# A change to a kernel

A Trainium2 kernel in raw Bass. Each change is traced through the code before it is run; then its result is given, and at the end why.

## The inputs

From the reference program:

~~~python
D_MODEL = 1024
BATCH = 1
SEQ = 128
DEPTH = 2
DEC_BATCH = 1
DEC_SEQ = 128
PAST_LEN = 128
GRID_W = 64
N_EVEN = (DEPTH + 1) // 2
N_ODD = DEPTH // 2
A_W = D_MODEL // 2
DH_A = 64
H_A = A_W // DH_A
NA_KH = 8
NA_KW = 16
QCB = 16
KCB = 32
NCB = GRID_W // QCB
B_W = D_MODEL // 2
DK = 128
DV = 128
H_B = B_W // DK
CONV_K = 3
CHUNK = 64
MIX_W = A_W + B_W
IN_COLS = 3 * A_W + 4 * B_W + 4 * H_B
POOL_WINDOWS = (2, 4, 8, 16)
POOL_G = D_MODEL // len(POOL_WINDOWS)
D_FF = 7 * D_MODEL // 2
N_EXP = 8
TOP_K = 2
EPS = 1e-6
NEG_INF = -1e30
kernel_name = 'hybrid_diffusion_prefix_step'
_drawn_inputs = setup_inputs
def setup_inputs(seed: int = 0) -> dict:
    key = jax.random.key(seed)
    keys = iter(jax.random.split(key, 40))
    def nrm(shape, scale):
        return jax.random.normal(next(keys), shape, jnp.float32) * scale
    d = D_MODEL
    dt = jnp.exp(jax.random.uniform(next(keys), (N_EVEN, 2, H_B), jnp.float32, math.log(1e-3), math.log(1e-1)))
    a_log = jnp.log(jax.random.uniform(next(keys), (N_EVEN, 2, H_B), jnp.float32, 1.0, 16.0))
    return {
        'x_prompt': nrm((BATCH, SEQ, d), 1.0),
        'x_sample': nrm((DEC_BATCH, DEC_SEQ, d), 1.0),
        'cache_k_ctx': nrm((DEC_BATCH, N_EVEN, PAST_LEN, H_A, DH_A), 1.0),
        'cache_v_ctx': nrm((DEC_BATCH, N_EVEN, PAST_LEN, H_A, DH_A), 1.0),
        'state_delta': nrm((DEC_BATCH, N_EVEN, 2, H_B, DK, DV), 0.1),
        'c': nrm((DEC_BATCH, d), 1.0),
        'c_ctx': nrm((d,), 1.0),
        'w_mod': nrm((DEPTH, d, 6 * d), 0.5 * d ** -0.5),
        'b_mod': nrm((DEPTH, 6 * d), 0.02),
        'norm_g': 1.0 + nrm((DEPTH, 2, d), 0.1),
        'final_g': 1.0 + nrm((d,), 0.1),
        'w_in': nrm((N_EVEN, d, IN_COLS), d ** -0.5),
        'conv_w': nrm((N_EVEN, CONV_K, 3 * B_W), CONV_K ** -0.5),
        'a_log': a_log,
        'dt_bias': dt + jnp.log(-jnp.expm1(-dt)),
        'rpb': nrm((N_EVEN, H_A, 2 * NA_KH - 1, 2 * NA_KW - 1), 0.1),
        'o_gain': 1.0 + nrm((N_EVEN, DV), 0.1),
        'w_out': nrm((N_EVEN, MIX_W, d), MIX_W ** -0.5),
        'ffn_gate': nrm((N_EVEN, d, D_FF), d ** -0.5),
        'ffn_up': nrm((N_EVEN, d, D_FF), d ** -0.5),
        'ffn_down': nrm((N_EVEN, D_FF, d), D_FF ** -0.5),
        'pool_w': nrm((N_ODD, len(POOL_WINDOWS), POOL_G, POOL_G), POOL_G ** -0.5),
        'pool_scale': 1.0 + nrm((N_ODD, d), 0.1),
        'w_router': nrm((N_ODD, d, N_EXP), d ** -0.5),
        'moe_gate': nrm((N_ODD, N_EXP, d, D_FF), d ** -0.5),
        'moe_up': nrm((N_ODD, N_EXP, d, D_FF), d ** -0.5),
        'moe_down': nrm((N_ODD, N_EXP, D_FF, d), D_FF ** -0.5),
    }
def setup_inputs(seed=0):
    import zlib
    import numpy as np
    out = dict(_drawn_inputs(seed))
    spreads = {}
    factors = {'rpb': 32.299, 'o_gain': 3.639, 'cache_k_ctx': 3.035}
    for name, (base, spread) in spreads.items():
        noise = np.random.default_rng([zlib.crc32(name.encode()), seed]).standard_normal(out[name].shape)
        drawn = base * np.exp(spread * noise) if base else spread * noise
        out[name] = __import__('jax').numpy.asarray(drawn.astype(out[name].dtype))
    for name, factor in factors.items():
        out[name] = (out[name] * factor).astype(out[name].dtype)
    return out
~~~

## The kernel

This version passes the check below. Parts that the changes do not touch are left out, as marked.

~~~python
from contextlib import ExitStack
import concourse.bass as bass
from concourse import mybir
F32 = mybir.dt.float32
R32 = mybir.dt.float32r
I32 = mybir.dt.int32
U32 = mybir.dt.uint32
BF16 = mybir.dt.bfloat16
ALU = mybir.AluOpType
ACT = mybir.ActivationFunctionType
AX = mybir.AxisListType
P = 128
D = 1024
KT = D // P
NB = 2
H_A, DH_A, A_W = 8, 64, 512
H_B, DK, B_W = 4, 128, 512
GRID_W = 64
# ... lines 19 to 23 left out
N_EXP = 8
# ... lines 25 to 28 left out
RAW = 6
SPLIT = 3
LEVELS = 7
MOD_FIRST = 4
MOD_WIN = 6
MOD_FFN = MOD_FIRST + MOD_WIN
WIN = 2 * MOD_FIRST
WOUT = WIN + 14 + 2 * MOD_WIN
FFN = WOUT + 4
FFN_CHUNK = 6 + 4
MOE = FFN + 4 + 4 + FFN_CHUNK * (NC - 1) + 2
UNROLL = 3
UNITS_E = 6 * NC
assert MOD_FFN + 2 * NC == 24 and (NC - 1) % UNROLL == 0
assert FFN_CHUNK * UNROLL % RAW == 0 and MOE % RAW == 0 and UNITS_E % RAW == 0
WIN_ORDER = (("b", 3), ("b", 4), ("b", 5), ("aq", 0), ("ak", 1), ("av", 2), ("z", 6))
SEMS = """LT_saved L_beta L_masked L_turned ab_saved ab_turned acc_added acc_zeroed act_step attnT_saved
attn_masked attn_turned band_ready band_scaled beta_ready bias_loaded bias_masked cache_loaded
cols_saved consts_ready conv_done conv_mid conv_sum counts_turned csil_ready csplit_ready ct_ready
decay_ready diag_ready diff_ready dve_step egc_ready finalg_loaded g_ready gates_saved gates_turned
# ... lines 49 to 57 stand in the diff
weights_used x1_tmp x_loaded x_updated xg_hi xg_lo xn_ready xn_turned xx_saved xx_turned yT_hi
yT_lo y_hi y_lo y_ready y_stored y_turned yb_ready yp_ready yss_ready ystd_ready z_gained zr_ready""".split()
def win_unit(i, h=0):
# ... lines 61 to 63 left out
def ffn_unit(u):
    return FFN + 8 + FFN_CHUNK * u
def rep(ap, axis, n):
    shape = list(ap.shape)
    shape.insert(axis, n)
    return ap.unsqueeze(axis).broadcast_to(shape)
def build(nc, x_prompt, x_sample, cache_k, cache_v, state0, c, c_ctx, w_mod, b_mod, norm_g, final_g,
# ... lines 71 to 74 left out
    with top:
# ... lines 76 to 78 left out
        raw_full = [top.enter_context(nc.semaphore(f"raw_full{i}")) for i in range(RAW)]
        ps = top.enter_context(nc.psum_tensor("ps", [P, 8, 512], F32))
# ... lines 81 to 84 left out
        ident = sbuf(top, "ident", [P])
        ones = sbuf(top, "ones", [P])
        eps = sbuf(top, "eps", [1])
# ... lines 88 to 105 left out
        tri = sbuf(mixer, "tri", [4, P])
        lev = sbuf(mixer, "lev", [LEVELS, 2, P], BF16)
        b_ch = sbuf(mixer, "b_ch", [12, 256])
        R = sbuf(mixer, "R", [16, P])
# ... lines 110 to 114 left out
        bias = sbuf(mixer, "bias", [H_A, P])
# ... lines 116 to 122 left out
        sm = sbuf(mixer, "sm", [24, 16])
# ... lines 124 to 135 left out
        T = [sbuf(work, f"T{i}", [16, P]) for i in range(7)]
        work.close()
        decay, attn, LT, CTa, X, XT, M1 = T
# ... lines 139 to 141 left out
        diag = sbuf(tail, "diag", [4, 4, P])
# ... lines 143 to 175 left out
        finalg = diag[:, 0:2].rearrange("p a k n -> p (a k n)")
# ... lines 177 to 179 left out
        def load(sp, n, k, src, first=False):
            if not first:
                sp.wait_ge(s["lo_ready"], n - RAW + 1)
            sp.dma_start(raw[:, k % RAW], src).then_inc(raw_full[k % RAW], 16)
        def split_hi(act, n, k, turn):
            act.wait_ge(raw_full[k % RAW], 16 * turn)
            act.wait_ge(s["weights_used"], n + 1)
            nc.scalar.activation(w_hi[:, k % SPLIT], raw[:, k % RAW], ACT.Copy).then_inc(s["hi_ready"], 1)
        def split_lo(dve, n, k):
            dve.wait_ge(s["hi_ready"], n + 1)
            nc.vector.tensor_tensor(w_lo[:, k % SPLIT], raw[:, k % RAW], w_hi[:, k % SPLIT].bitcast(F32),
                                    ALU.subtract).then_inc(s["lo_ready"], 1)
# ... lines 192 to 195 left out
        def multiply(pe, n, k, xh, xl, kt0, banks, start, stop):
            pe.wait_ge(s["lo_ready"], n + 1)
            for i, (b, bank) in enumerate(banks):
                cut = slice(b * P, b * P + P)
# ... lines 200 to 277 left out
        def _(pool):
            steps = [0]
            def step(ins):
                steps[0] += 1
                ins.then_inc(s["pool_step"], 1)
                pool.wait_ge(s["pool_step"], steps[0])
# ... lines 284 to 290 left out
            nc.gpsimd.tensor_tensor(fold[:, :], ident[:, 0:2], ident[:, 2:4], ALU.add).then_inc(s["consts_ready"], 1)
# ... lines 292 to 296 left out
            pool.sem_inc(s["tri_ready"], 1)
            step(nc.gpsimd.memset(rev[:, :], 0.0))
            for r in range(NROW):
                cut = slice(r * GRID_W, (r + 1) * GRID_W)
                keep(rev[cut, cut], [[1, GRID_W]], 1 - GRID_W, 1, fill=1.0, op=ALU.not_equal)
            step(nc.gpsimd.memset(lev[:, :, :, :], 0.0))
            for l in range(LEVELS):
                h = 1 << l
                v = lev[:, l].rearrange("p d (b r) -> p d b r", r=2 * h)
# ... lines 306 to 313 left out
            for r in range(NROW):
                v = bias[r * GRID_W:(r + 1) * GRID_W].rearrange("p h (r c) -> p (h r) c", r=NROW)
# ... lines 316 to 319 left out
            pool.wait_ge(s["g_ready"], 1)
            pool.wait_ge(s["mod_cols_saved"], MOD_FFN)
            nc.gpsimd.tensor_copy(attn[:, :, :], rep(sm[:, 8], 2, P)).then_inc(s["grep_ready"], 1)
# ... lines 323 to 350 stand in the diff
                    nc.gpsimd.tensor_tensor(ct[:, 8 * b:8 * b + 8].rearrange("p (d h) n -> p d h n", d=2),
                                            LT[:, 8 * b:8 * b + 8].rearrange("p (d h) n -> p d h n", d=2),
                                            rep(lev[:, l], 2, H_B), ALU.mult).then_inc(s["ct_ready"], 1)
            pool.wait_ge(s["m1_turned"], 20)
            pool.wait_ge(s["kdf_ready"], 1)
            pool.wait_ge(s["ktok_saved"], 1)
            for d in range(2):
                nc.gpsimd.tensor_tensor(CTa[:, 4 * d:4 * d + 4], b_ch[:, 8:10].rearrange("p a (c n) -> p (a c) n", n=P),
                                        rep(sm[:, 13, 4 * d:4 * d + 4], 2, P), ALU.mult).then_inc(s["kd_ready"], 1)
# ... lines 360 to 362 left out
            def gates(i):
                pool.wait_ge(s["mod_cols_saved"], (MOD_FFN, MOD_FFN + 1, MOD_FFN + NC, MOD_FFN + NC)[i])
                if i == 2:
                    pool.wait_ge(s["pgate_ready"], 1)
                gate = pgate if i == 2 else mcol[:, i // 2, 24 * (i % 2) + 16:24 * (i % 2) + 24]
                if i:
                    pool.wait_ge(s["gates_turned"], i)
                for b in range(NB):
                    for h in range(2):
                        nc.gpsimd.tensor_tensor(diag[:, 2 * b + h], rep(ident[:, :], 1, 4),
                                                rep(gate[:, 4 * h:4 * h + 4, b], 2, P), ALU.mult)\
                            .then_inc(s["diag_ready"], 1)
# ... lines 375 to 393 left out
        def _(act):
            steps = [0]
            def step(ins):
                steps[0] += 1
                ins.then_inc(s["act_step"], 1)
                act.wait_ge(s["act_step"], steps[0])
            def fetch(dst, src, name):
                act.dma_start(dst, src).then_inc(s[name], 16)
# ... lines 402 to 419 left out
            def copy_row(n, m, j, bank):
                act.wait_ge(s["weights_used"], used(n))
                nc.scalar.activation(m[0:4, j], ps[0:4, bank, :], ACT.Copy).then_inc(s["mod_rows_copied"], 1)
            def norm(i):
# ... lines 424 to 432 left out
                nc.scalar.activation(std[:, :], var[:, :], ACT.Sqrt).then_inc(s["std_ready"], 1)
            def modulate(m, i, hTf, hTh=None):
                for b in range(NB):
                    act.wait_ge(s["xn_turned"], 2 * m + b + 1)
                    for t in range(4, KT):
                        last = nc.scalar.activation(hTf[:, t, b * P:b * P + P], ps[:, 4 + 2 * b + t // 4, (t % 4) * P:(t % 4 + 1) * P],
                                                    ACT.Identity, scale=scp[:, i, t, b:b + 1],
                                                    bias=mcol[:, i // 2, 24 * (i % 2) + t, b:b + 1])
# ... lines 441 to 456 left out
            def copy_proj(i):
# ... lines 458 to 468 left out
                nc.scalar.activation(out, src, ACT.Copy, scale=scale).then_inc(s["proj_saved"], 1)
# ... lines 470 to 487 left out
            nc.scalar.activation(sm[:, 4], sm[:, 3], ACT.Ln, bias=1.0).then_inc(s["softplus_l"], 1)
            def conv_tmp(t):
                return (LT if t < 8 else CTa)[:, 2 * (t % 8):2 * (t % 8) + 2]
            act.wait_ge(s["mod_cols_saved"], MOD_FFN)
            for t in range(12):
                nc.scalar.activation(conv_tmp(t), b_ch[:, t], ACT.Identity, scale=conv_cols[:, 1, t:t + 1])\
                    .then_inc(s["conv_mid"], 1)
            act.wait_ge(s["k_turned"], 1)
            nc.scalar.activation(kcT[:, :, :], ps[:, 4].rearrange("p (a n) -> p a n", n=P), ACT.Copy).then_inc(s["k_saved"], 1)
            nc.scalar.activation(kc[:, :], ps[:, 5], ACT.Copy).then_inc(s["k_saved"], 1)
# ... lines 498 to 500 left out
            for j in range(3):
                act.wait_ge(s["conv_sum"], 12 + 4 * j + 4)
                nc.scalar.activation(b_ch[:, 4 * j:4 * j + 4], (LT[:, 8 * j:8 * j + 8] if j < 2 else CTa[:, 0:8])
# ... lines 504 to 507 left out
            nc.scalar.activation(R.rearrange("p (a c) n -> p a (c n)", c=2), b_ch[:, 0:8], ACT.Square).then_inc(s["sq_ready"], 1)
            act.wait_ge(s["gc_saved"], 1)
            nc.scalar.activation(sm[:, 12], sm[:, 10], ACT.Exp).then_inc(s["egc_ready"], 1)
# ... lines 511 to 516 stand in the diff
            for b in range(NB):
                act.wait_ge(s["diff_ready"], b + 1)
                nc.scalar.activation(decay[:, 8 * b:8 * b + 8], decay[:, 8 * b:8 * b + 8], ACT.Exp, scale=-1.0)\
                    .then_inc(s["decay_ready"], 1)
            for i in range(3):
# ... lines 522 to 536 stand in the diff
                    nc.scalar.activation(M1[:, 4 * g:4 * g + 4].rearrange("p a n -> p (a n)"), ps[:, g], ACT.Copy)\
                        .then_inc(s["m1_saved"], 1)
            for g in range(4):
                act.wait_ge(s["vnew_turned"], g + 1)
                nc.scalar.activation(M1[:, 4 * g:4 * g + 4].rearrange("p a n -> p (a n)"), ps[:, g], ACT.Copy)\
                    .then_inc(s["vnew_saved"], 1)
            act.wait_ge(s["o_b_turned"], 2)
            nc.scalar.activation(y[:, 0, 512:1024], ps[:, 4], ACT.Copy).then_inc(s["ob0_ready"], 1)
            act.wait_ge(s["state_turned"], 1)
            nc.scalar.activation(CTa[:, 8:16].rearrange("p (a c) n -> p a (c n)", c=4), ps[:, 0:2, :], ACT.Copy)\
# ... lines 547 to 550 left out
            nc.scalar.activation(sm[:, 16, 0:8], sm[:, 15, 0:8], ACT.Sqrt).then_inc(s["ystd_ready"], 1)
            def save_gate(i):
                act.wait_ge(s["gates_turned"], i + 1)
                if i:
                    act.wait_ge(s["x_updated"], i)
                nc.scalar.activation(gate_bc.rearrange("p b (h n) -> p (b h) n", n=512), ps[:, 0:4, :], ACT.Copy)\
                    .then_inc(s["gates_saved"], 1)
            act.wait_ge(s["y_turned"], 2)
            act.wait_ge(s["state_stored"], 48)
# ... lines 560 to 566 stand in the diff
            modulate(1, 1, hTf1, hTh1)
            def ffn_split(n, k, turn, count):
                for i in range(count):
                    split_hi(act, n + i, k + i, turn + (k + i) // RAW + 1)
# ... lines 571 to 574 left out
            def ffn_boundary(n, k, turn, c):
                ffn_split(n, k, turn, 3)
                for b in range(NB):
                    act.wait_ge(s["h_turned"], NB * c + b + 1)
                    nc.scalar.activation(hcTh[:, :, b * P:b * P + P], ps[:, 2 * b, :].rearrange("p (t n) -> p t n", n=P),
# ... lines 580 to 586 stand in the diff
                for u in range(UNROLL):
                    k = ffn_unit(u)
                    n = k + FFN_CHUNK * UNROLL * r
                    turn = FFN_CHUNK * UNROLL // RAW * r
                    ffn_split(n, k, turn, 2)
                    copy_row(n - 1, m41, 1, 1)
                    ffn_split(n + 2, k + 2, turn, 2)
                    ffn_silu(n + 1)
                    ffn_split(n + 4, k + 4, turn, 2)
                    ffn_boundary(n + 6, k + 6, turn, UNROLL * r + u + 1)
            ffn_split(MOE - 2, MOE - 2, 0, 2)
            copy_row(MOE - 3, m41, 1, 1)
            save_gate(1)
            norm(2)
            fetch(poolw[:, :, :], pool_w[0].rearrange("g (t p) n -> p (g t) n", p=P), "poolw_loaded")
            save_gate(2)
# ... lines 603 to 610 stand in the diff
            act.wait_ge(s["route_dd"], 1)
            nc.scalar.activation(rt[:, 5, :, 1:2], rt[:, 5, :, 0:1], ACT.Exp).then_inc(s["route_exp"], 1)
            def save_gathered(q, cnt):
                act.wait_ge(s["gathered_hi"], cnt)
                nc.scalar.activation(hTh1[:, :, q * P:q * P + P].rearrange("p (a c) n -> p a c n", c=4),
                                     ps[:, 6:8, :].rearrange("p a (c n) -> p a c n", n=P), ACT.Copy).then_inc(s["xg_hi"], 1)
            def save_result(n_last):
                act.wait_ge(s["weights_used"], used(n_last))
                nc.scalar.activation(yh.rearrange("p (a n) -> p a n", n=512), ps[:, 2:4, :], ACT.Copy).then_inc(s["y_hi"], 1)
            def expert(n0, turn0, hbase, q, j):
                def save_hidden(cnt):
                    act.wait_ge(s["h_turned"], cnt + 1)
                    nc.scalar.activation(hcTh[:, :, 0:P], ps[:, 4, :].rearrange("p (t n) -> p t n", n=P), ACT.Copy)\
# ... lines 624 to 627 left out
                def chunk(cc, peeled):
                    m = n0 + 6 * cc - 2
                    for k in range(6):
# ... lines 631 to 634 left out
                        split_hi(act, m + k, 4 + k, turn0 + cc + (4 + k) // RAW)
                        if k == 3:
                            gate_silu(m + 1)
                for k in range(4):
                    split_hi(act, n0 + k, k, turn0 + 1)
# ... lines 640 to 645 left out
                    chunk(cc, 0)
                split_hi(act, n0 + UNITS_E - 2, 4, turn0 + NC)
                save_hidden(hbase + NC - 1)
# ... lines 649 to 654 stand in the diff
                with act.Fori(0, N_EXP // 2) as e2:
                    for q in range(2):
                        j = p * N_EXP + e2 * 2 + q
                        expert(MOE + UNITS_E * j, MOE // RAW + NC * j, NB * NC + NC * j, q, j)
# ... lines 659 to 661 left out
        def _(dve):
            steps = [0]
            VT = nc.vector.tensor_tensor
            def step(ins):
                steps[0] += 1
                ins.then_inc(s["dve_step"], 1)
                dve.wait_ge(s["dve_step"], steps[0])
# ... lines 669 to 681 left out
            def save_cols(count, bank, f, chunks=1):
                dve.wait_ge(s["mod_cols_turned"], count + 1)
                VT(mcol_all[:, bass.ds(4 * f, 4 * chunks), :],
                   ps[:, bank, 0:8 * chunks].rearrange("p (k b) -> p k b", b=NB),
                   rep(flat(bcol)[:, bass.ds(4 * f, 4 * chunks)], 2, NB), ALU.add).then_inc(s["mod_cols_saved"], 1)
            def scales(i, saved):
                dve.wait_ge(s["mod_cols_saved"], saved)
# ... lines 689 to 744 left out
            nc.vector.scalar_tensor_tensor(col(8).rearrange("p (b n) -> p b n", b=NB), col(7).rearrange("p (b n) -> p b n", b=NB),
                                           -1.0, rep(sm[:, 5, 0:8], 1, NB), ALU.mult, ALU.mult).then_inc(s["g_ready"], 1)
# ... lines 747 to 762 left out
            for b in range(NB):
                dve.wait_ge(s["gcrow_turned"], b + 1)
                for d in range(2):
                    cut = slice(8 * b + 4 * d, 8 * b + 4 * d + 4)
                    last = VT(decay[:, cut], ps[:, 6 + d].rearrange("p (h n) -> p h n", n=P),
                              rep(sm[:, 10, cut], 2, P), ALU.subtract)
                step(last)
                nc.vector.tensor_scalar(decay[:, 8 * b:8 * b + 8], decay[:, 8 * b:8 * b + 8], 0.0, None, ALU.max)\
                    .then_inc(s["diff_ready"], 1)
            PR = (X[:, 0:8], X[:, 8:16], XT[:, 0:8])
            mx = sm[:, 18:21].rearrange("p a (c n) -> p (a c) n", n=8)
            den = sm[:, 21:23].rearrange("p a (c n) -> p (a c) n", n=8)
            dve.wait_ge(s["bias_masked"], 1)
            for i in range(3):
                dve.wait_ge(s["scores_turned"], i + 1)
                nc.vector.tensor_reduce(mx[:, i], ps[:, 2 * i:2 * i + 2, :].rearrange("p a (c n) -> p (a c) n", n=P),
                                        AX.X, ALU.max).then_inc(s["mx_ready"], 1)
            dve.wait_ge(s["mx_ready"], 3)
            step(VT(mx[:, 3], mx[:, 1], mx[:, 2], ALU.max))
# ... lines 782 to 793 stand in the diff
                    last = VT(y[:, b, 0:512].rearrange("p (a r n) -> p a r n", r=2, n=DH_A)[:, :, par],
# ... lines 795 to 811 stand in the diff
            dve.wait_ge(s["egc_ready"], 1)
            for d in range(2):
                last = VT(R[:, 8 + 4 * d:12 + 4 * d], bank(6 + d), rep(sm[:, 12, 8 + 4 * d:12 + 4 * d], 2, P), ALU.mult)
            step(last)
            for d in range(2):
# ... lines 817 to 835 stand in the diff
                VT(XT[:, cut], rep(ident[:, :], 1, 4), XT[:, cut], ALU.subtract).then_inc(s["xx_saved"], 1)
            with dve.Fori(0, LEVELS - 1) as l:
                dve.wait_ge(s["xx_saved"], 4 * l + 4)
                for g in range(4):
                    cut = slice(4 * g, 4 * g + 4)
# ... lines 841 to 846 stand in the diff
            step(last)
            yb1 = y[:, 1, 512:1024].rearrange("p (h n) -> p h n", n=P)
            step(VT(yb1, bank(5), R[:, 0:4], ALU.add))
            step(VT(yb1, yb1, R[:, 4:8], ALU.add))
            dve.wait_ge(s["ob0_ready"], 1)
            for b in range(NB):
                yb = y[:, b, 512:1024].rearrange("p (h n) -> p h n", n=P)
                last = VT(R[:, 8 + 4 * b:12 + 4 * b], yb, yb, ALU.mult)
            step(last)
            step(nc.vector.tensor_reduce(sm[:, 14, 0:8], R[:, 8:16], AX.X, ALU.add))
            nc.vector.tensor_scalar(sm[:, 15, 0:8], sm[:, 14, 0:8], 1.0 / DK, EPS, ALU.mult, ALU.add).then_inc(s["yss_ready"], 1)
            dve.wait_ge(s["ystd_ready"], 1)
            dve.wait_ge(s["z_gained"], 1)
            step(nc.vector.reciprocal(sm[:, 17, 0:8], sm[:, 16, 0:8]))
            for b in range(NB):
                yb = y[:, b, 512:1024].rearrange("p (h n) -> p h n", n=P)
                last = VT(yb, yb, rep(sm[:, 17, 4 * b:4 * b + 4], 2, P), ALU.mult)
            step(last)
            VT(y[:, :, 512:1024], y[:, :, 512:1024], z[:, :, :], ALU.mult).then_inc(s["yb_ready"], 1)
            for b in range(NB):
# ... lines 867 to 873 stand in the diff
            def update(i, n_last):
                dve.wait_ge(s["gates_saved"], i + 1)
                if n_last is not None:
# ... lines 877 to 884 left out
            update(0, FFN - 1)
            norm(1)
            modulate(1, 1, hTf1, hTh1, hTl1)
            def ffn_lo(n, k, count):
                for i in range(count):
                    split_lo(dve, n + i, k + i)
# ... lines 891 to 895 left out
            def ffn_boundary(n, k, c, first=False):
                ffn_lo(n, k, 2)
                if not first:
                    save_cols(MOD_FFN + c - 1, 1, MOD_FFN + 2 * (c - 1), 2)
                for b in range(NB):
                    dve.wait_ge(s["hc_hi"], NB * c + b + 1)
# ... lines 902 to 908 stand in the diff
                for u in range(UNROLL):
                    k = ffn_unit(u)
                    n = k + FFN_CHUNK * UNROLL * r
                    ffn_lo(n, k, 6)
                    ffn_hidden(n + 3, UNROLL * r + u + 1)
                    ffn_boundary(n + 6, k + 6, UNROLL * r + u + 1)
            ffn_lo(MOE - 2, MOE - 2, 2)
# ... lines 916 to 919 left out
            VT(pgate[:, :, :], mcol[:, 1, 16:24], rep(pscale_cols, 2, NB), ALU.mult).then_inc(s["pgate_ready"], 1)
            dve.wait_ge(s["counts_turned"], 1)
            step(nc.vector.reciprocal(tmp[:, 0], ps[:, 3]))
            step(VT(flat(band), flat(band), tmp[:, 0], ALU.mult))
            VT(band[:, :, :], band[:, :, :], rep(ident[:, :], 1, 4), ALU.subtract).then_inc(s["band_scaled"], 1)
            norm(2)
            for b in range(NB):
                dve.wait_ge(s["pooled"], b + 1)
                VT(hTf1[:, :, b * P:b * P + P], ps[:, 2 * b:2 * b + 2, :].rearrange("p a (c n) -> p (a c) n", n=P),
                   rep(scp[:, 2, :, b], 2, P), ALU.mult).then_inc(s["yp_ready"], 1)
# ... lines 930 to 933 left out
            dve.wait_ge(s["logits_turned"], 1)
# ... lines 935 to 947 left out
            dve.sem_inc(s["mask_ready"], 1)
# ... lines 949 to 956 left out
            dve.wait_ge(s["pos_turned"], 1)
            step(nc.vector.scalar_tensor_tensor(rt[:, 11].rearrange("p b e -> p (b e)"), ps[:, 1, 0:16], 1.0,
                                                rt[:, 7].rearrange("p b e -> p (b e)"), ALU.add, ALU.mult))
            for q in range(NB):
                cut = slice(N_EXP * q, N_EXP * q + N_EXP)
# ... lines 962 to 1039 left out
            dve.wait_ge(s["gates_saved"], 4)
# ... lines 1041 to 1045 left out
            dve.wait_ge(s["finalg_loaded"], 16)
# ... lines 1047 to 1050 left out
        def _(pe):
            MM = nc.tensor.matmul
            def turn(out, src, n=P):
                return nc.tensor.transpose(out, src, ident[0:n, 0:n])
            pe.sem_inc(s["weights_used"], SPLIT)
            pe.wait_ge(s["consts_ready"], 1)
            pe.wait_ge(s["rows_loaded"], 96)
            turn(ps[:, 7, 0:92], rowsA[0:92, :], 92).then_inc(s["rows_turned"], 1)
            turn(ps[:, 6, 128:224], rowsB[0:96, :], 96).then_inc(s["rows_turned"], 1)
# ... lines 1060 to 1067 left out
            def mod_cols(m, slots, bank):
# ... lines 1069 to 1072 left out
                last.then_inc(s["mod_cols_turned"], 1)
# ... lines 1074 to 1080 left out
            for f in range(MOD_FIRST + 1):
                if f < MOD_FIRST:
                    if f == 3:
                        pe.wait_ge(s["mod_rows_copied"], 1)
                    mod_product(mod_unit(f), mod_unit(f), csp, f % 3)
                if f:
                    pe.wait_ge(s["mod_rows_copied"], f)
                    if f >= 2:
                        pe.wait_ge(s["mod_cols_saved"], f - 1)
# ... lines 1090 to 1097 left out
            for i, (kind, _) in enumerate(WIN_ORDER):
# ... lines 1099 to 1101 left out
                if i >= 2:
                    pe.wait_ge(s["proj_saved"], i - 1)
# ... lines 1104 to 1123 left out
                if i:
                    pe.wait_ge(s["mod_rows_copied"], f)
                if i < MOD_WIN:
                    mod_product(mod_unit(f), mod_unit(f), csp, 2)
                if i:
                    pe.wait_ge(s["mod_cols_saved"], f - 1)
                    mod_cols(m4, [(f - 1) % 3], 3)
            pe.wait_ge(s["proj_saved"], 7)
            pe.wait_ge(s["mod_cols_saved"], MOD_FFN)
# ... lines 1133 to 1139 left out
            pe.wait_ge(s["tri_ready"], 1)
# ... lines 1141 to 1144 left out
            MM(ps[:, 6, 16:32], ones[:, :], sm[:, 8], start=True, stop=True).then_inc(s["gc_turned"], 1)
            def scores(q_blk, kT, k0, bank0, biased):
                if biased:
                    for par in range(2):
                        MM(ps[:, bank0 + par, :], rev[:, :], bias.rearrange("p (a r) n -> p r a n", r=2)[:, par], start=True, stop=False)
                for a in range(4):
                    for par in range(2):
                        rowsl = slice(64 * par, 64 * par + 64)
# ... lines 1153 to 1162 left out
            for b in range(NB):
                if b:
                    pe.wait_ge(s["diff_ready"], b)
# ... lines 1166 to 1171 stand in the diff
            for i in range(3):
# ... lines 1173 to 1179 stand in the diff
                    cut = slice(h * DH_A, h * DH_A + DH_A)
                    last = MM(ps[:, b, cut], PT[b][:, at], vA[:, b, cut], start=True, stop=b == 0)
# ... lines 1182 to 1200 stand in the diff
            last.then_inc(s["v_turned"], 1)
            for h in range(H_B):
                last = turn(ps[:, 6, h * P:h * P + P], tile(1, h, 0))
            last.then_inc(s["ktok_turned"], 1)
            pe.wait_ge(s["ktok_saved"], 1)
            for d in range(2):
# ... lines 1207 to 1220 stand in the diff
                for half in range(2):
                    l = 2 * r + half
                    ct = (CTa, decay)[half]
                    def m1(g):
# ... lines 1225 to 1227 left out
                        for i in range(4 * g, 4 * g + 4):
                            last = MM(ps[:, g, (i % 4) * P:(i % 4 + 1) * P], ct[:, i], X[:, i], start=True, stop=True)
                        last.then_inc(s["m1_turned"], 1)
                    def xx(g):
                        pe.wait_ge(s["m1_saved"], 4 * l + g + 1)
                        pe.wait_ge(s["xx_saved"], 4 * l + g + 3)
                        for i in range(4 * g, 4 * g + 4):
                            cut = slice((i % 4) * P, (i % 4 + 1) * P)
                            MM(ps[:, 4 + 2 * (g % 2), cut], XT[:, i], M1[:, i], start=True, stop=True)
                            last = MM(ps[:, 5 + 2 * (g % 2), cut], M1[:, i], XT[:, i], start=True, stop=True)
# ... lines 1238 to 1261 left out
            last.then_inc(s["qs_turned"], 1)
# ... lines 1263 to 1276 left out
            def gates(i):
                for q in range(4):
                    pe.wait_ge(s["diag_ready"], 4 * i + q + 1)
                    last = MM(ps[:, q, :], ones[:, :], diag[:, q].rearrange("p a n -> p (a n)"), start=True, stop=True)
                last.then_inc(s["gates_turned"], 1)
# ... lines 1282 to 1284 left out
            pe.wait_ge(s["gates_saved"], 1)
# ... lines 1286 to 1294 left out
            def ffn_boundary(n, k, c, first=False):
# ... lines 1296 to 1303 left out
                if not first:
                    pe.wait_ge(s["mod_cols_saved"], MOD_FFN + c)
# ... lines 1306 to 1312 left out
            with pe.Fori(0, (NC - 1) // UNROLL) as r:
                for u in range(UNROLL):
# ... lines 1315 to 1319 left out
                    pe.wait_ge(s["mod_rows_copied"], MOD_FFN + 2 * c)
# ... lines 1321 to 1323 left out
            pe.wait_ge(s["mod_rows_copied"], 24)
            pe.wait_ge(s["hc_lo"], NB * NC)
            gates(1)
            ffn_down_proj(MOE - 2, MOE - 2, stop=True)
            pe.wait_ge(s["gates_saved"], 2)
            mod_cols(m41, (0, 1), 1)
            pe.wait_ge(s["band_ready"], 1)
            MM(ps[:, 3, :], ones[:, :], flat(band), start=True, stop=True).then_inc(s["counts_turned"], 1)
            pe.wait_ge(s["band_scaled"], 1)
            for b in range(NB):
# ... lines 1334 to 1337 left out
                last.then_inc(s["pooled"], 1)
            pe.wait_ge(s["poolw_loaded"], 16)
# ... lines 1340 to 1342 left out
                    for t in range(2):
                        last = MM(ps[:, 4 + 2 * b + g // 2, (g % 2) * 256:(g % 2 + 1) * 256], hTf1[:, 2 * g + t, b * P:b * P + P],
                                  poolw[:, 2 * g + t, :], start=t == 0, stop=t == 1)
# ... lines 1346 to 1355 stand in the diff
                    last = MM(ps[:, 0, 8 * b:8 * b + 8], hTf1[:, t, b * P:b * P + P], w_rt[:, t, :], start=t == 0, stop=t == KT - 1)
            last.then_inc(s["logits_turned"], 1)
            for b in range(NB):
                for t in range(KT):
                    last = turn(ps[:, 4 + 2 * b + t // 4, (t % 4) * P:(t % 4 + 1) * P], hTf1[:, t, b * P:b * P + P])
                last.then_inc(s["htok_turned"], 1)
            pe.wait_ge(s["mask_ready"], 1)
            MM(ps[:, 1, 0:8], sup[:, :], rt[:, 7, 0], start=True, stop=True)
            MM(ps[:, 1, 8:16], ones[:, :], rt[:, 7, 0], start=True, stop=False)
            MM(ps[:, 1, 8:16], sup[:, :], rt[:, 7, 1], start=False, stop=True)
            MM(ps[:, 1, 16:24], ones[:, :], rt[:, 7, 0], start=True, stop=False)
            MM(ps[:, 1, 16:24], ones[:, :], rt[:, 7, 1], start=False, stop=True).then_inc(s["pos_turned"], 1)
            def gather_hi(cnt):
                pe.wait_ge(s["st_ready"], cnt)
                for b in range(NB):
                    turn(ps[:, 5, b * P:b * P + P], ST[:, b].bitcast(F32))
# ... lines 1372 to 1383 left out
            def expert(n0, hbase, q, j):
# ... lines 1385 to 1423 left out
                    down_proj(m + 4, 8)
                    turn_hidden(hbase + cc)
                pe.wait_ge(s["hc_lo"], hbase + NC)
# ... lines 1427 to 1436 stand in the diff
            with pe.Fori(0, passes) as p:
                with pe.Fori(0, N_EXP // 2) as e2:
                    for q in range(2):
# ... lines 1440 to 1445 left out
_INS = ["x_prompt", "x_sample", "cache_k_ctx", "cache_v_ctx", "state_delta", "c", "c_ctx", "w_mod", "b_mod", "norm_g",
        "final_g", "w_in", "conv_w", "a_log", "dt_bias", "rpb", "o_gain", "w_out", "ffn_gate", "ffn_up", "ffn_down",
# ... lines 1448 to 1465 left out
~~~

## The check

Each version is built for the chip and then run in the instruction-level simulator with its race detector on. The run must end, and the outputs must be finite and agree with the reference within bounds. A version can fail by a data race, a semaphore race, a deadlock, NaN or inf, wrong values, a read of memory that it has not written, or a refusal by the build. The simulator fills memory that was never written with NaN and refuses most reads of bytes that still belong to an earlier tile.

## Change 1, to the kernel above

~~~diff
--- before.py
+++ after.py
@@ -49,9 +49,9 @@
 gathered_hi gathered_lo gc_saved gc_turned gcrow_turned grep_ready hT_by_scalar
 hT_by_vector h_hi_ready h_lo_ready h_ready h_turned hc_hi hc_lo hi_ready htok_hi htok_lo
 htok_turned k_saved k_turned kd_ready kdf_ready kn_ready ks_turned ktok_saved ktok_turned lo_ready
-logits_turned m1_saved m1_turned mask_ready mod_cols_saved mod_cols_turned mod_rows_copied mx_ready
+len_diag len_inverse len_turned logits_turned m1_saved m1_turned mask_ready mod_cols_saved mod_cols_turned mod_rows_copied mx_ready
 npass_ready o_b_turned o_turned oa_ready ob0_ready pT_saved p_exp p_in p_turned pgate_ready pool_mixed
-pool_step pooled poolw_loaded pos_turned proj_saved qn_ready qs_turned result_zeroed rhs_ready
+pool_step pooled poolw_loaded pos_turned proj_saved qk_turned qn_ready qs_turned result_zeroed rhs_ready
 route_dd route_exp rows_loaded rows_turned rq_ready s_saved scattered scores_turned scp_ready
 silu_ready silu_z small_loaded soft_in softplus_l sq_ready ss_turned st_ready state_saved
 state_stored state_turned std_ready sumsq_ready tri_ready v_turned var_ready vnew_saved vnew_turned
@@ -323,28 +323,20 @@
             pool.wait_ge(s["silu_z"], 1)
             nc.gpsimd.tensor_tensor(z.rearrange("p b (h v) -> p (b h) v", v=DK), z.rearrange("p b (h v) -> p (b h) v", v=DK),
                                     rep(ogain[:, :], 1, 8), ALU.mult).then_inc(s["z_gained"], 1)
+            pool.wait_ge(s["len_inverse"], 1)
+            nc.gpsimd.tensor_tensor(LT[:, 0:8], rep(ident[:, :], 1, 8), rep(sm[:, 17, 0:8], 2, P), ALU.mult)\
+                .then_inc(s["len_diag"], 1)
             for b in range(NB):
                 pool.wait_ge(s["L_beta"], b + 1)
-                for t, m, name in ((decay, 2, "L_masked"), (attn, 0, "attn_masked")):
-                    v = t[:, 8 * b:8 * b + 8].rearrange("p (d h) n -> p d h n", d=2)
-                    nc.gpsimd.tensor_tensor(v, v, rep(tri[:, m:m + 2], 2, H_B), ALU.mult).then_inc(s[name], 1)
-            pool.wait_ge(s["oa_ready"], 2)
-            for g in range(4):
-                cut = slice(4 * g, 4 * g + 4)
-                if g % 2 == 0:
-                    pool.wait_ge(s["L_masked"], g // 2 + 1)
-                nc.gpsimd.tensor_tensor(X[:, cut], decay[:, cut], rep(lev[:, 0, 1 - g % 2], 1, 4), ALU.mult)\
-                    .then_inc(s["x1_tmp"], 1)
-            pool.wait_ge(s["LT_saved"], 1)
-            for g in range(4):
-                cut = slice(4 * g, 4 * g + 4)
-                nc.gpsimd.tensor_tensor(XT[:, cut], LT[:, cut], rep(lev[:, 0, g % 2], 1, 4), ALU.mult)\
-                    .then_inc(s["x1_tmp"], 1)
+                v = attn[:, 8 * b:8 * b + 8].rearrange("p (d h) n -> p d h n", d=2)
+                nc.gpsimd.tensor_tensor(v, v, rep(tri[:, 0:2], 2, H_B), ALU.mult).then_inc(s["attn_masked"], 1)
             for l in range(1, LEVELS):
                 ct = (CTa, decay)[(l - 1) % 2]
+                if l == 1:
+                    pool.wait_ge(s["LT_saved"], 1)
                 if l == 2:
                     pool.wait_ge(s["L_turned"], 1)
-                    pool.wait_ge(s["x1_tmp"], 8)
+                    pool.wait_ge(s["x1_tmp"], 1)
                 if l >= 3:
                     pool.wait_ge(s["m1_turned"], 4 * (l - 2))
                 for b in range(NB):
@@ -511,6 +503,8 @@
             nc.scalar.activation(sm[:, 13], sm[:, 11], ACT.Exp).then_inc(s["kdf_ready"], 1)
             PR = (X[:, 0:8], X[:, 8:16], XT[:, 0:8])
             PT = (M1[:, 0:8], M1[:, 8:16], XT[:, 8:16])
+            act.wait_ge(s["ss_turned"], 1)
+            nc.scalar.activation(sm[:, 16], ps[:, 6, 0:16], ACT.Sqrt, bias=eps[:, 0:1]).then_inc(s["rq_ready"], 1)
             for i in range(3):
                 act.wait_ge(s["p_in"], i + 1)
                 nc.scalar.activation(PR[i], PR[i], ACT.Exp).then_inc(s["p_exp"], 1)
@@ -522,15 +516,14 @@
                 act.wait_ge(s["p_turned"], i + 1)
                 nc.scalar.activation(PT[i].rearrange("p (a c) n -> p a (c n)", c=4), ps[:, 2 * i:2 * i + 2, :], ACT.Copy)\
                     .then_inc(s["pT_saved"], 1)
-            act.wait_ge(s["ss_turned"], 1)
-            nc.scalar.activation(LT.rearrange("p (a c) n -> p a (c n)", c=4), ps[:, 4:8, :], ACT.Sqrt, bias=eps[:, 0:1])\
-                .then_inc(s["rq_ready"], 1)
+            for n in range(WOUT, WOUT + SPLIT):
+                split_hi(act, n, n, n // RAW + 1)
             act.wait_ge(s["ktok_turned"], 1)
             nc.scalar.activation(b_ch[:, 8:10], ps[:, 6].rearrange("p (a n) -> p a n", a=2), ACT.Copy).then_inc(s["ktok_saved"], 1)
             act.wait_ge(s["L_turned"], 1)
-            nc.scalar.activation(LT.rearrange("p (a c) n -> p a (c n)", c=4), ps[:, 4:8, :], ACT.Copy).then_inc(s["LT_saved"], 1)
+            nc.scalar.activation(LT.rearrange("p (a c) n -> p a (c n)", c=4), ps[:, 0:4, :], ACT.Copy).then_inc(s["LT_saved"], 1)
             act.wait_ge(s["attn_turned"], 1)
-            nc.scalar.activation(attn.rearrange("p (a c) n -> p a (c n)", c=4), ps[:, 0:4, :], ACT.Copy).then_inc(s["attnT_saved"], 1)
+            nc.scalar.activation(attn.rearrange("p (a c) n -> p a (c n)", c=4), ps[:, 4:8, :], ACT.Copy).then_inc(s["attnT_saved"], 1)
             with act.Fori(0, LEVELS - 1) as l:
                 for g in range(4):
                     act.wait_ge(s["m1_turned"], 4 * l + g + 1)
@@ -560,7 +553,7 @@
             for b in range(NB):
                 nc.scalar.activation(hTh1[:, :, b * P:b * P + P], ps[:, 2 * b:2 * b + 2, :].rearrange("p a (c n) -> p (a c) n", n=P),
                                      ACT.Copy).then_inc(s["yT_hi"], 1)
-            for n in range(WOUT, FFN):
+            for n in range(WOUT + SPLIT, FFN + 2):
                 split_hi(act, n, n, n // RAW + 1)
             save_gate(0)
             norm(1)
@@ -580,7 +573,7 @@
                                          ACT.Copy).then_inc(s["hc_hi"], 1)
                 ffn_split(n + 3, k + 3, turn, 1)
                 copy_row(n + 1, m41, 0, 3)
-            ffn_split(FFN, FFN, 0, 4)
+            ffn_split(FFN + 2, FFN + 2, 0, 2)
             ffn_silu(FFN + 1)
             ffn_boundary(FFN + 4, FFN + 4, 0, 0)
             with act.Fori(0, (NC - 1) // UNROLL) as r:
@@ -603,8 +596,6 @@
             norm(3)
             fetch(w_rt[:, :, :], w_router[0].rearrange("(t p) e -> p t e", p=P), "poolw_loaded")
             modulate(2, 3, hTf1)
-            save_gate(3)
-            fetch(finalg, final_g.partition_broadcast(P), "finalg_loaded")
             for b in range(NB):
                 act.wait_ge(s["htok_turned"], b + 1)
                 nc.scalar.activation(htok_h[:, b], ps[:, 4 + 2 * b:6 + 2 * b, :], ACT.Copy).then_inc(s["htok_hi"], 1)
@@ -649,6 +640,8 @@
                 split_hi(act, n0 + UNITS_E - 1, 5, turn0 + NC)
             act.wait_ge(s["npass_ready"], 1)
             passes = nc.scalar.value_load(npass[0:1, 0:1], min_val=1, max_val=2)
+            save_gate(3)
+            fetch(finalg, final_g.partition_broadcast(P), "finalg_loaded")
             save_gathered(0, 1)
             act.wait_ge(s["result_zeroed"], 1)
             with act.Fori(0, passes) as p:
@@ -782,12 +775,22 @@
             for i in range(3):
                 VT(PR[i], ps[:, 2 * i:2 * i + 2, :].rearrange("p a (c n) -> p (a c) n", n=P),
                    rep(mx[:, 0 if i == 0 else 3], 2, P), ALU.subtract).then_inc(s["p_in"], 1)
+            dve.wait_ge(s["rq_ready"], 1)
+            nc.vector.reciprocal(sm[:, 17], sm[:, 16]).then_inc(s["len_inverse"], 1)
+            dve.wait_ge(s["len_inverse"], 1)
+            VT(LT[:, 8:16], rep(ident[:, :], 1, 8), rep(sm[:, 17, 8:16], 2, P), ALU.mult).then_inc(s["len_diag"], 1)
             for i in range(3):
                 dve.wait_ge(s["p_exp"], i + 1)
                 last = nc.vector.tensor_reduce(den[:, i], PR[i], AX.X, ALU.add)
             step(last)
             step(VT(den[:, 1], den[:, 1], den[:, 2], ALU.add))
             step(nc.vector.reciprocal(den[:, 0:2], den[:, 0:2]))
+            dve.wait_ge(s["len_turned"], 1)
+            qv = b_ch[:, 0:4].rearrange("p a (c n) -> p (a c) n", n=P)
+            kv = b_ch[:, 4:8].rearrange("p a (c n) -> p (a c) n", n=P)
+            inv = ps[:, 4:8, :].rearrange("p a (c n) -> p (a c) n", n=P)
+            VT(kv, kv, inv[:, 8:16], ALU.mult).then_inc(s["kn_ready"], 1)
+            nc.vector.scalar_tensor_tensor(qv, qv, DK ** -0.5, inv[:, 0:8], ALU.mult, ALU.mult).then_inc(s["qn_ready"], 1)
             for b in range(NB):
                 dve.wait_ge(s["o_turned"], b + 1)
                 for par in range(2):
@@ -795,17 +798,35 @@
                               ps[:, b].rearrange("p (a r n) -> p a r n", r=2, n=DH_A)[:, :, par],
                               rep(den[:, b, 4 * par:4 * par + 4], 2, DH_A), ALU.mult)
                 last.then_inc(s["oa_ready"], 1)
-            dve.wait_ge(s["rq_ready"], 1)
-            step(nc.vector.reciprocal(LT[:, :, :], LT[:, :, :]))
-            qv = b_ch[:, 0:4].rearrange("p a (c n) -> p (a c) n", n=P)
-            kv = b_ch[:, 4:8].rearrange("p a (c n) -> p (a c) n", n=P)
-            nc.vector.scalar_tensor_tensor(qv, qv, DK ** -0.5, LT[:, 0:8], ALU.mult, ALU.mult).then_inc(s["qn_ready"], 1)
-            VT(kv, kv, LT[:, 8:16], ALU.mult).then_inc(s["kn_ready"], 1)
+            def bank(i):
+                return ps[:, i].rearrange("p (h n) -> p h n", n=P)
+            for n in range(WOUT, WOUT + 2):
+                split_lo(dve, n, n)
+            for b in range(NB):
+                dve.wait_ge(s["qk_turned"], b + 1)
+                dve.wait_ge(s["decay_ready"], b + 1)
+                for d in range(2):
+                    cut = slice(8 * b + 4 * d, 8 * b + 4 * d + 4)
+                    last = VT(attn[:, cut], bank(2 + b), decay[:, cut], ALU.mult)
+                step(last)
+                for d in range(2):
+                    cut = slice(8 * b + 4 * d, 8 * b + 4 * d + 4)
+                    last = VT(decay[:, cut], bank(b), decay[:, cut], ALU.mult)
+                step(last)
+                VT(decay[:, 8 * b:8 * b + 8], decay[:, 8 * b:8 * b + 8], rep(sm[:, 9, 8 * b:8 * b + 8], 2, P), ALU.mult)\
+                    .then_inc(s["L_beta"], 1)
+                dve.wait_ge(s["L_beta"], b + 1)
+                dve.wait_ge(s["tri_ready"], 1)
+                v = decay[:, 8 * b:8 * b + 8].rearrange("p (d h) n -> p d h n", d=2)
+                VT(v, v, rep(tri[:, 2:4], 2, H_B), ALU.mult).then_inc(s["L_masked"], 1)
+            dve.wait_ge(s["L_masked"], 2)
+            for g in range(4):
+                cut = slice(4 * g, 4 * g + 4)
+                last = VT(X[:, cut], decay[:, cut], rep(lev[:, 0, 1 - g % 2], 1, 4), ALU.mult)
+            last.then_inc(s["x1_tmp"], 1)
             dve.wait_ge(s["v_turned"], 1)
             dve.wait_ge(s["beta_ready"], 1)
             dve.wait_ge(s["gc_saved"], 1)
-            def bank(i):
-                return ps[:, i].rearrange("p (h n) -> p h n", n=P)
             for d in range(2):
                 VT(R[:, 4 * d:4 * d + 4], bank(4), rep(sm[:, 9, 4 * d:4 * d + 4], 2, P), ALU.mult)
             dve.wait_ge(s["ks_turned"], 1)
@@ -817,19 +838,11 @@
                 last = VT(R[:, 8 + 4 * d:12 + 4 * d], bank(5), R[:, 8 + 4 * d:12 + 4 * d], ALU.subtract)
             step(last)
             VT(R[:, 8:16], R[:, 8:16], rep(sm[:, 9, 8:16], 2, P), ALU.mult).then_inc(s["rhs_ready"], 1)
-            for b in range(NB):
-                dve.wait_ge(s["decay_ready"], b + 1)
-                for d in range(2):
-                    cut = slice(8 * b + 4 * d, 8 * b + 4 * d + 4)
-                    last = VT(attn[:, cut], bank(2 + b), decay[:, cut], ALU.mult)
-                step(last)
-                for d in range(2):
-                    cut = slice(8 * b + 4 * d, 8 * b + 4 * d + 4)
-                    last = VT(decay[:, cut], bank(b), decay[:, cut], ALU.mult)
-                step(last)
-                VT(decay[:, 8 * b:8 * b + 8], decay[:, 8 * b:8 * b + 8], rep(sm[:, 9, 8 * b:8 * b + 8], 2, P), ALU.mult)\
-                    .then_inc(s["L_beta"], 1)
-            dve.wait_ge(s["x1_tmp"], 8)
+            dve.wait_ge(s["LT_saved"], 1)
+            for g in range(4):
+                cut = slice(4 * g, 4 * g + 4)
+                last = VT(XT[:, cut], LT[:, cut], rep(lev[:, 0, g % 2], 1, 4), ALU.mult)
+            step(last)
             for g in range(4):
                 cut = slice(4 * g, 4 * g + 4)
                 VT(X[:, cut], rep(ident[:, :], 1, 4), X[:, cut], ALU.subtract)
@@ -841,6 +854,7 @@
                     dve.wait_ge(s["xx_turned"], 4 * l + g + 1)
                     VT(X[:, cut], X[:, cut], bank(4 + 2 * (g % 2)), ALU.subtract)
                     VT(XT[:, cut], XT[:, cut], bank(5 + 2 * (g % 2)), ALU.subtract).then_inc(s["xx_saved"], 1)
+            split_lo(dve, WOUT + 2, WOUT + 2)
             dve.wait_ge(s["qs_turned"], 1)
             for d in range(2):
                 last = VT(R[:, 4 * d:4 * d + 4], bank(6 + d), rep(sm[:, 12, 8 + 4 * d:12 + 4 * d], 2, P), ALU.mult)
@@ -867,7 +881,7 @@
                 dve.wait_ge(s["yT_hi"], b + 1)
                 VT(hTl1[:, :, b * P:b * P + P], ps[:, 2 * b:2 * b + 2, :].rearrange("p a (c n) -> p (a c) n", n=P),
                    hTh1[:, :, b * P:b * P + P].bitcast(F32), ALU.subtract).then_inc(s["yT_lo"], 1)
-            for n in range(WOUT, FFN):
+            for n in range(WOUT + SPLIT, FFN + 2):
                 split_lo(dve, n, n)
             step(nc.vector.memset(csp1.bitcast(F32), 0.0))
             split_conditions(csp1)
@@ -902,7 +916,7 @@
                     VT(hcTl[:, :, b * P:b * P + P], ps[:, 2 * b, :].rearrange("p (t n) -> p t n", n=P),
                        hcTh[:, :, b * P:b * P + P].bitcast(F32), ALU.subtract).then_inc(s["hc_lo"], 1)
                 ffn_lo(n + 2, k + 2, 2)
-            ffn_lo(FFN, FFN, 4)
+            ffn_lo(FFN + 2, FFN + 2, 2)
             ffn_hidden(FFN + 3, 0)
             ffn_boundary(FFN + 4, FFN + 4, 0, first=True)
             with dve.Fori(0, (NC - 1) // UNROLL) as r:
@@ -1166,6 +1180,11 @@
                 for i in range(8):
                     last = MM(ps[:, 6 + i // 4, (i % 4) * P:(i % 4 + 1) * P], attn[:, 8 * b + i], tri[:, 1 - i // 4], start=True, stop=True)
                 last.then_inc(s["gcrow_turned"], 1)
+            pe.wait_ge(s["sq_ready"], 1)
+            pe.wait_ge(s["diff_ready"], 2)
+            for i in range(16):
+                last = MM(ps[:, 6, i:i + 1], R[:, i], ones[:, 0:1], start=True, stop=True)
+            last.then_inc(s["ss_turned"], 1)
             PR = (X[:, 0:8], X[:, 8:16], XT[:, 0:8])
             PT = (M1[:, 0:8], M1[:, 8:16], XT[:, 8:16])
             pe.wait_ge(s["p_exp"], 3)
@@ -1173,7 +1192,13 @@
                 for h in range(8):
                     last = turn(ps[:, 2 * i + h // 4, (h % 4) * P:(h % 4 + 1) * P], PR[i][:, h])
                 last.then_inc(s["p_turned"], 1)
-            pe.wait_ge(s["pT_saved"], 3)
+            pe.wait_ge(s["len_diag"], 2)
+            for i in range(4):
+                if i == 2:
+                    pe.wait_ge(s["pT_saved"], 3)
+                last = MM(ps[:, 4 + (i + 2) % 4, :], ones[:, :], LT[:, 4 * ((i + 2) % 4):4 * ((i + 2) % 4) + 4].rearrange("p a n -> p (a n)"),
+                          start=True, stop=True)
+            last.then_inc(s["len_turned"], 1)
             for b in range(NB):
                 for h in range(H_A):
                     at = 4 * (h % 2) + h // 2
@@ -1182,19 +1207,16 @@
                     if b:
                         last = MM(ps[:, b, cut], PT[2][:, at], vc[:, cut], start=False, stop=True)
                 last.then_inc(s["o_turned"], 1)
-            pe.wait_ge(s["sq_ready"], 1)
-            pe.wait_ge(s["diff_ready"], 2)
-            for i in range(4):
-                last = MM(ps[:, 4 + i, :], ones[:, :], R[:, 4 * i:4 * i + 4].rearrange("p a n -> p (a n)"), start=True, stop=True)
-            last.then_inc(s["ss_turned"], 1)
             def tile(i, h, b):
                 return b_ch[:, 4 * i + h, b * P:b * P + P]
             pe.wait_ge(s["kn_ready"], 1)
+            pe.wait_ge(s["qn_ready"], 1)
             pe.wait_ge(s["oa_ready"], 2)
             for b in range(NB):
                 for h in range(H_B):
                     MM(ps[:, b, h * P:h * P + P], tile(1, h, b), tile(1, h, b), start=True, stop=True)
-                    MM(ps[:, 2 + b, h * P:h * P + P], tile(0, h, b), tile(1, h, b), start=True, stop=True)
+                    last = MM(ps[:, 2 + b, h * P:h * P + P], tile(0, h, b), tile(1, h, b), start=True, stop=True)
+                last.then_inc(s["qk_turned"], 1)
             for b in range(NB):
                 for h in range(H_B):
                     last = turn(ps[:, 4 + b, h * P:h * P + P], tile(2, h, b))
@@ -1207,14 +1229,14 @@
                 for h in range(H_B):
                     last = MM(ps[:, 6 + d, h * P:h * P + P], tile(1, h, 1), s0[:, d, h], start=True, stop=True)
             last.then_inc(s["ks_turned"], 1)
-            pe.wait_ge(s["rhs_ready"], 1)
             pe.wait_ge(s["L_masked"], 2)
             for i in range(16):
-                last = turn(ps[:, 4 + i // 4, (i % 4) * P:(i % 4 + 1) * P], decay[:, i])
+                last = turn(ps[:, i // 4, (i % 4) * P:(i % 4 + 1) * P], decay[:, i])
             last.then_inc(s["L_turned"], 1)
             pe.wait_ge(s["attn_masked"], 2)
+            pe.wait_ge(s["rhs_ready"], 1)
             for i in range(16):
-                last = turn(ps[:, i // 4, (i % 4) * P:(i % 4 + 1) * P], attn[:, i])
+                last = turn(ps[:, 4 + i // 4, (i % 4) * P:(i % 4 + 1) * P], attn[:, i])
             last.then_inc(s["attn_turned"], 1)
             pe.wait_ge(s["attnT_saved"], 1)
             with pe.Fori(0, (LEVELS - 1) // 2) as r:
@@ -1346,10 +1368,9 @@
             last.then_inc(s["pool_mixed"], 1)
             gates(2)
             turn_xn(2, 3, xn1)
-            gates(3)
             pe.wait_ge(s["hT_by_vector"], 6)
             pe.wait_ge(s["hT_by_scalar"], 6)
-            pe.wait_ge(s["gates_saved"], 4)
+            pe.wait_ge(s["gates_saved"], 3)
             pe.wait_ge(s["poolw_loaded"], 32)
             for b in range(NB):
                 for t in range(KT):
@@ -1427,10 +1448,12 @@
                 down_proj(n0 + UNITS_E - 2, 4, stop=True)
             pe.wait_ge(s["npass_ready"], 1)
             passes = nc.tensor.value_load(npass[0:1, 0:1], min_val=1, max_val=2)
+            gates(3)
             pe.wait_ge(s["htok_lo"], 2)
             gather_hi(1)
             pe.wait_ge(s["xg_hi"], 1)
             gather_part(htok_l, "gathered_lo")
+            pe.wait_ge(s["gates_saved"], 4)
             for k in range(2):
                 last = MM(ps[:, 2 + k, :], zr[:, 0:P], zr[:, P:P + 512], start=True, stop=True)
             last.then_inc(s["result_zeroed"], 1)
~~~

### Trace

1. The hunks, in order.
- SEMS gains `len_diag`, `len_inverse`, `len_turned` and `qk_turned`.
- Pool builds half of a diagonal in `LT[:, 0:8]`. It keeps only the `attn` mask, loses the X/XT products, and waits `LT_saved` at l=1 and `x1_tmp` 1 at l=2.
- ACT takes a 16-column Sqrt of bank 6 into `sm[:, 16]`, splits WOUT..WOUT+2 early and WOUT+3..FFN+1 later. LT is now copied from banks 0-3 and attn from 4-7. `save_gate(3)` and the finalg fetch move behind npass.
- DVE gets the reciprocal, the other diagonal half, kn before qn, the L/attn work, the decay mask, X and XT, and earlier `split_lo`.
- PE gets 16 one-column sums, `len_turned` and `qk_turned`, swapped transpose banks, and a later `gates(3)`.

2. Is the new normalisation the same arithmetic? `R[:, 2a+c]` holds the squares of `b_ch[:, a]`, half c, with channels on partitions. `MM(ps[:, 6, i:i+1], R[:, i], ones[:, 0:1])` gives each token's sum in column i. After Sqrt and reciprocal, `LT[p,i,n]` = ident[p,n]·inv[p,i], and ones.T @ LT gives inv[n,i] on every partition. Trip order (i+2)%4 is 2,3,0,1: bank 6 takes LT 8:12, bank 7 12:16, bank 4 0:4, bank 5 4:8. Thus `inv[:, 0:8]` is q and `inv[:, 8:16]` is k, matching `b_ch` 0:4 and 4:8. All sixteen tiles of LT are written.

3. Bank 6 before the sums: gcrow results sat in 6 and 7. `diff_ready` 2 follows `step(last)`, so DVE has read both. The sixteen start=True matmuls clear bits but keep data, and none accumulates. ACT reads columns 0:16 after `ss_turned`. PE next writes bank 6 after `len_diag` 2, which descends from `rq_ready`. Banks 4 and 5 held the transposed scores; `if i == 2: pe.wait_ge(s["pT_saved"], 3)` covers them. The o products in banks 0 and 1 come later still.

4. Could the new chain lock? ACT waits `ss_turned` before the score Exps. PE issues the sums before `p_exp` 3 and needs `sq_ready` (earlier on ACT) and `diff_ready` 2 (earlier on DVE). DVE posts `p_in` three times before waiting `rq_ready`. Pool needs `silu_z` before its diagonal. No such increment stands in ACT's printed stretch from Square to LT_saved, and the old Pool needed it before L_masked, hence before LT_saved, so it precedes Square. `len_diag` reaches 2, one from Pool and one from DVE. `len_turned` needs that and `pT_saved` 3, whose Exps and transposes wait on nothing later. No cycle appears.

5. LT as diagonal storage: conv data in LT is read by ACT into `b_ch` before Square reads `b_ch`; later `rq_ready` reaches Pool through `len_inverse`. PE's reads of LT come before its `L_turned` transposes, and ACT overwrites LT only after `L_turned`. Matmuls complete in program order, as the Trainium skill's TensorE page states.

6. kn and qn each read one PSUM and one SBUF tensor, which is legal on VectorE. PE waits both and `oa_ready` 2 before banks 0-3, then v in 4/5 and ktok in 6. Those banks held inv, whose reads are complete at `qn_ready` and `kn_ready`.

7. `sm[:, 9]` is now read by the L_beta multiply before `dve.wait_ge(s["beta_ready"], 1)`. Is beta ordered? Its writer is in omitted lines. If ACT wrote it, the printed ACT stretch after Square has no such write, and the DVE waits on `rq_ready` and `decay_ready` come from later in-order ACT work. If Pool wrote it, the write precedes the diagonal in Pool's stream, and `len_turned` requires that later Pool work. If DVE wrote it, many `step` waits on later DVE instructions intervene. Each possible producer is covered by ordering, though the exact write is unseen.

8. QK for b=0: banks 0 and 2 finish at `qk_turned` 1, and DVE reads 2 then 0 while PE fills 1 and 3. For b=1 it needs 2. `decay_ready` has the same b+1. attn is stepped before L_beta, so Pool masks complete attn. Decay is masked by DVE after its own `L_beta` wait and after `tri_ready`, with tri[2:4] as before.

9. DVE newly reads `lev`, which Pool builds after `tri_ready`. The earlier `dve.wait_ge(s["bias_masked"], 1)` belongs to a Pool stage after lev. In addition `len_turned` comes after the much later Pool diagonal. That settles this read better than `tri_ready` would.

10. X overwrites scores: PE read them before `p_turned`, DVE summed them, and `o_turned` 2 came before X. PT in `XT[:, 8:16]` was read by the same o products. X is written after `L_masked` 2. XT waits `LT_saved`. The `step(last)` on XT also covers the earlier X writes on in-order DVE before ident−X.

11. Level matrices: l=1 writes CTa after `LT_saved`. l=2 overwrites decay after `L_turned` and `x1_tmp` 1, the last of the four X reads. l=3 reuses CTa after m1_turned 4, the middle case; l=6 waits 16. The old count of 8 is gone from every printed waiter.

12. Swapped banks: L into 0-3 waits `L_masked` 2, behind all DVE reads of QK. attn into 4-7 additionally waits `rhs_ready`, behind v and ks reads. `attnT_saved` follows ACT's LT copy, so m1 in 0-3 and xx in 4-7 are both released. rhs itself needs no LT_saved, so removing its wait ahead of L makes no loop.

13. Weight ring: WOUT=34, FFN=38. `split_hi` for 36 needs weights_used 37 = 3+34, so units 0..33, all earlier on PE. DVE splits 34 and 35, then 36 after the level loop. The next range is 37..39; unit 39 needs weights_used 40, so unit 36, possible during output projection. Then 40 and 41 complete the former FFN group. lo_ready stays in unit order, and turns n//6+1 are unchanged. Loading 40 needs lo_ready 35. SP's surrounding waits are left out.

14. Late gate: logits now need gates_saved 3, releasing banks 0-3. PE's `gates(3)` follows `npass_ready`; the DVE read of `ps[:, 1, 0:16]` is stepped before npass can be derived from the counts. ACT waits gates_turned 4, then finalg may reuse diag. Zeroing banks 2 and 3 waits gates_saved 4. ACT reaches `save_gate(3)` before `xg_hi`, matching PE's order. Omitted DVE lines after npass cannot be checked for another bank-1 read.

15. `sm[:, 16]` and `sm[:, 17]` lie outside mx 18:21 and den 21:23, and their later y-norm use is far behind. The riskiest printed access is the early `sm[:, 9]` read, closed by `dve.wait_ge(s["decay_ready"], b + 1)` with `len_turned`. No printed line yields a failure; the forecast is a clean run, with residual doubt in SP and routing lines.

Verdict before the run: it passes the check (chance of passing: 82 in 100).

### Result

The version passed the check.

## Why change 1 passed

A near version failed with a data race:

~~~text
RaceCondition: Single-core race (core 0)
WRITE(diag) without proper synchronization with prior op WRITE(diag) which is Pool instruction #112, but this WRITE is only synchronized with Pool instructions through #111. The current op is SDMA packets on HWDGE queue of Activation (qActDynamicHW) engines 0,1,2,3,4,5,6,7,8,9,10,11,12,13,14,15 (#18 on engine 0).
Prior Instruction I-863 :  PL TensorTensor wait:S[gates_turned]>=3 out=[dt.float32@diag_set:[[2048, 128], [1, 512]]] in=[dt.float32@ident_set:[[128, 128], [0, 4], [1, 128]], dt.float32@mcol_set+176:[[192, 128], [2, 4], [0, 128]]] op=AluOpType.mult  update:S[diag_ready]++1
[cut]
~~~

From that version to this one:

~~~diff
--- before.py
+++ after.py
@@ -597,5 +597,4 @@
             fetch(w_rt[:, :, :], w_router[0].rearrange("(t p) e -> p t e", p=P), "poolw_loaded")
             modulate(2, 3, hTf1)
-            fetch(finalg, final_g.partition_broadcast(P), "finalg_loaded")
             for b in range(NB):
                 act.wait_ge(s["htok_turned"], b + 1)
@@ -643,4 +642,5 @@
             passes = nc.scalar.value_load(npass[0:1, 0:1], min_val=1, max_val=2)
             save_gate(3)
+            fetch(finalg, final_g.partition_broadcast(P), "finalg_loaded")
             save_gathered(0, 1)
             act.wait_ge(s["result_zeroed"], 1)
~~~

The easiest break is in the tail of the kernel. `finalg` is `diag[:, 0:2]`, so the final-gain DMA lands on bytes that Pool's fourth gate round fills and PE then reads.

The change moves `gates(3)` on PE and `save_gate(3)` on ACT behind `npass_ready`. Pool still writes `diag` as soon as `gates_turned` is 3.

The near version left `fetch(finalg, ...)` after `modulate(2, 3, hTf1)`. There ACT had passed only `save_gate(2)`, that is `gates_turned` 3, which likely orders it behind the third round. The message says so: the DMA on qActDynamicHW writes `diag`, is synchronised with Pool only through #111, and collides with #112, the TensorTensor that waits `gates_turned`>=3 and writes `diag` from its start. PE's reads for the fourth round were unordered too, by the code (not run separately).

Here the fetch follows `save_gate(3)`, whose `act.wait_ge(s["gates_turned"], i + 1)` is a wait for 4. PE increments to 4 on the last of four matmuls, after `diag_ready` 13 to 16, so all four Pool writes are done and all four blocks are read.

The deciding rule comes from code and message: a DMA may overwrite a buffer that engines other than its issuer write and read only after a wait descending from its last write and last read.

On a chip. No chip run of this version is shown, and a pass in the simulator leaves that open.

The trace in hindsight. The forecast was right. Step 14 decided it for the place that the near run exposes: "ACT waits gates_turned 4, then finalg may reuse diag". It did not spell out that `diag_ready` 16 stands behind that count, and step 15 named the `sm[:, 9]` read as the riskiest access instead. Step 7 rested on an unseen writer of `sm[:, 9]` and argued each possible engine. Steps 13 and 14 left SP's lines and the routing reads open. The pass settles these doubts for the simulator's run only.

To carry over. When a PE/ACT gate round is moved later while its operand buffer is also a DMA destination under another name, check that the DMA moves with it, behind a wait that covers the round's last write and last read.
